# A change to a kernel

A Trainium2 kernel in raw Bass. Each change is traced through the code before it is run; then its result is given, and at the end why.

## The inputs

From the reference program:

~~~python
D_MODEL = 1024
BATCH = 1
SEQ = 1024
DEPTH = 1
MEM_LEN = 256
D_MIX = D_MODEL
SB_HEAD_DIM = 64
SB_WIDTH = D_MIX // 2
SB_HEADS = SB_WIDTH // SB_HEAD_DIM
POOL_WIDTH = D_MIX - SB_WIDTH
POOL_WINDOWS = (2, 4, 8, 16)
POOL_GROUPS = len(POOL_WINDOWS)
POOL_GROUP_DIM = POOL_WIDTH // POOL_GROUPS
IN_COLS = 3 * SB_WIDTH + POOL_WIDTH
Q_BLOCK = 128
MEM_HEADS = 4
MEM_HEAD_DIM = D_MODEL // MEM_HEADS
D_FF = 256 * ((8 * D_MODEL // 3 + 255) // 256)
FFN_RESIDUAL_WEIGHT = 0.5
EPS = 1e-6
kernel_name = "hybrid_stickbreaking_pool_macaron_layer"
_drawn_inputs = setup_inputs
def setup_inputs(seed: int = 0) -> dict:
    key = jax.random.key(seed)
    ks = jax.random.split(key, 24)
    def dense(k, shape, fan_in):
        return jax.random.normal(k, shape, jnp.float32) * fan_in ** -0.5
    def gain(k, shape):
        return 1.0 + 0.02 * jax.random.normal(k, shape, jnp.float32)
    L, D = DEPTH, D_MODEL
    return {
        "x": jax.random.normal(ks[0], (BATCH, SEQ, D), jnp.float32),
        "mem": jax.random.normal(ks[1], (BATCH, MEM_LEN, D), jnp.float32),
        "ffn1_norm": gain(ks[2], (L, D)),
        "ffn1_w_gate": dense(ks[3], (L, D, D_FF), D),
        "ffn1_w_up": dense(ks[4], (L, D, D_FF), D),
        "ffn1_w_down": dense(ks[5], (L, D_FF, D), D_FF),
        "mix_norm": gain(ks[6], (L, D)),
        "w_in": dense(ks[7], (L, D, IN_COLS), D),
        "w_pool": dense(ks[8], (L, POOL_GROUPS, POOL_GROUP_DIM, POOL_GROUP_DIM), POOL_GROUP_DIM),
        "pool_scale": gain(ks[9], (L, POOL_WIDTH)),
        "w_out": dense(ks[10], (L, D_MIX, D), D_MIX),
        "mem_q_norm": gain(ks[11], (L, D)),
        "mem_kv_norm": gain(ks[12], (L, D)),
        "mem_w_q": dense(ks[13], (L, D, D), D),
        "mem_w_kv": dense(ks[14], (L, D, 2 * D), D),
        "mem_w_o": dense(ks[15], (L, D, D), D),
        "ffn2_norm": gain(ks[16], (L, D)),
        "ffn2_w_gate": dense(ks[17], (L, D, D_FF), D),
        "ffn2_w_up": dense(ks[18], (L, D, D_FF), D),
        "ffn2_w_down": dense(ks[19], (L, D_FF, D), D_FF),
        "final_norm": gain(ks[20], (D,)),
    }
def setup_inputs(seed=0):
    import zlib
    import numpy as np
    out = dict(_drawn_inputs(seed))
    spreads = {}
    factors = {'ffn1_norm': 6.43,
     'mix_norm': 4.202,
     'pool_scale': 5.936,
     'mem_q_norm': 8.0,
     'mem_kv_norm': 8.0,
     'ffn2_norm': 22.798,
     'final_norm': 8.691}
    for name, (base, spread) in spreads.items():
        noise = np.random.default_rng([zlib.crc32(name.encode()), seed]).standard_normal(out[name].shape)
        drawn = base * np.exp(spread * noise) if base else spread * noise
        out[name] = __import__('jax').numpy.asarray(drawn.astype(out[name].dtype))
    for name, factor in factors.items():
        out[name] = (out[name] * factor).astype(out[name].dtype)
    return out
~~~

## The kernel

This version passes the check below. Parts that the changes do not touch are left out, as marked.

~~~python
from contextlib import ExitStack
import concourse.bass as bass
from concourse import mybir
ALU = mybir.AluOpType
ACT = mybir.ActivationFunctionType
F32 = mybir.dt.float32
F32R = mybir.dt.float32r
AX_X = mybir.AxisListType.X
P = 128
HALF = 512
EPS = 1e-6
POOL_WINDOWS = (2, 4, 8, 16)
PAD = max(POOL_WINDOWS)
def layer_program(nc, x, mem, ffn1_norm, ffn1_w_gate, ffn1_w_up, ffn1_w_down, mix_norm, w_in, w_pool,
                  pool_scale, w_out, mem_q_norm, mem_kv_norm, mem_w_q, mem_w_kv, mem_w_o,
                  ffn2_norm, ffn2_w_gate, ffn2_w_up, ffn2_w_down, final_norm, out):
    _, SEQ, D = x.shape
    MEM = mem.shape[1]
    F = ffn1_w_gate.shape[2]
    DC = D // P
    TC = SEQ // P
    HT = HALF // P
    FC = F // P
    PAIRS = FC // 2
    MC = MEM // P
    SBW = D // 2
    HEADS = SBW // 64
# ... lines 28 to 31 left out
    NG = len(POOL_WINDOWS)
# ... lines 33 to 37 left out
    with ctx:
        def sb(name, shape, dt=F32, into=ctx):
            return into.enter_context(nc.sbuf_tensor(name, shape, dt))
        def sem(name):
            return ctx.enter_context(nc.semaphore(name))
        ARENA = 220
        def at(kib, name, shape, dt=F32):
            with ExitStack() as scope:
                if kib:
                    sb(f"gap_{name}", [P, kib * 256], F32, scope)
                return sb(name, shape, dt, scope)
        def laid(kib, *sets):
            made = {}
# ... lines 51 to 60 left out
        QC = DC // 2
        xT = at(0, "xT", [P, DC, SEQ])
# ... lines 63 to 102 left out
        gain_all = at(82, "gain_all", [P, D])
        squares = [at(place, f"sq_{place}", [P, 2, HALF]) for place in (94, 86)]
        sums_sq = [at(place, f"ssq_{place}", [P, SEQ]) for place in (98, 90)]
# ... lines 106 to 111 stand in the diff
                    [("wa_hi", [P, 2, DC, P], F32R), ("wa_lo", [P, 2, DC, P], F32R),
                     ("wa_raw", [P, 2, DC, P], F32)],
                    [("q_stack", [P, 2, SEQ], F32R), ("k_hi2", [P, 2, SEQ], F32R),
                     ("k_lo2", [P, 2, SEQ], F32R)],
# ... lines 116 to 142 left out
        wb_hi, wb_lo = r1["wb_hi"], r1["wb_lo"]
        wb_raw = at(94, "wb_raw", [P, 2, DC, P])
# ... lines 145 to 151 left out
        memT_hi, memT_lo, mem_rows, mem_tmp, mem_sq = (
# ... lines 153 to 159 left out
        wp_raw, wp_hi, wp_lo = r4["wp_raw"], r4["wp_hi"], r4["wp_lo"]
# ... lines 161 to 166 left out
        ones = sb("ones", [P, P])
        gains = sb("gains", [P, 5 * DC + NG])
        recip_count = sb("recip_count", [P, PAD])
# ... lines 170 to 174 left out
        mvar = sb("mvar", [P, 8, MC])
        fstat = sb("fstat", [P, 8, TC])
        q_spill_hi = nc.dram_tensor("q_spill_hi", [SBW, SEQ], F32).ap()
        q_spill_lo = nc.dram_tensor("q_spill_lo", [SBW, SEQ], F32).ap()
        k_spill_hi = nc.dram_tensor("k_spill_hi", [SBW, SEQ], F32).ap()
# ... lines 180 to 186 stand in the diff
        s_row_sq = sem("s_row_sq")
        s_xt_ps = sem("s_xt_ps")
        s_xt, s_xt_a = sem("s_xt"), sem("s_xt_a")
        s_sq, s_ssq, s_tot, s_var, s_std = sem("s_sq"), sem("s_ssq"), sem("s_tot"), sem("s_var"), sem("s_std")
        s_chain, s_diag, s_bc = sem("s_chain"), sem("s_diag"), sem("s_bc")
# ... lines 192 to 222 left out
        HOME = {"c11": "c11", "c21": "s6", "c12": "s1", "c22": "s7"}
# ... lines 224 to 312 left out
        def added_last(r, g, j, into):
            before = [h for h in range(g) if (j, into) in ADDS_2[h]]
# ... lines 315 to 326 left out
        a_half = sem("a_half")
# ... lines 328 to 342 stand in the diff
        b_out, b_ehi, b_free = sem("b_out"), sem("b_ehi"), sem("b_free")
        s_mem_in, s_mem_sq, s_mem_chain, s_mem_scaled = (
            sem("s_mem_in"), sem("s_mem_sq"), sem("s_mem_chain"), sem("s_mem_scaled"))
# ... lines 346 to 361 left out
        X_BY_ACT, X_BY_DVE, X_BANKS = (6, 2, 7, 4, 5), (0, 1, 3), (1, 3, 4, 5)
        SQ_ORDER = {3: (5, 4, 6, 7, 0, 1, 2, 3)}
        def tok(half):
            return slice(half * HALF, (half + 1) * HALF)
        def cols(w, n):
            return w[:, n * P:(n + 1) * P].rearrange("(c p) m -> p c m", p=P)
        def wide_cols(w, n):
            rows = slice((n % 2) * D // 2, (n % 2 + 1) * D // 2)
            return w[rows, (n // 2) * 2 * P:(n // 2 + 1) * 2 * P].rearrange("(e p) m -> p e m", p=P)
        def wide(buf, slot):
            return buf[:, slot].rearrange("p c m -> p (c m)").rearrange("p (e m) -> p e m", m=2 * P)
# ... lines 373 to 376 left out
        def plain(ap):
            return ap.bitcast(F32)
# ... lines 379 to 384 left out
        for half in range(2):
# ... lines 386 to 392 left out
        for n, (kind, j) in enumerate(A_TILES):
# ... lines 394 to 411 left out
        A_PROJ = len(a_units)
# ... lines 413 to 417 left out
        for kind, _, _ in a_units:
            a_slot.append(slot)
            slot = 1 - slot if kind in ("q", "k") else slot
        a_bank, a_after, a_hi_of, ring, holds = [], [], [], 0, {}
        for k, (kind, j, part) in enumerate(a_units):
            if kind == "v":
                bank = (part + 4) % TC
            else:
                bank, ring = 4 + ring, (ring + 1) % 4
            a_after.append(holds.get(bank, 0))
            holds[bank] = k + 1
            if bank < 4:
                z_banks_free = k + 1
# ... lines 431 to 448 stand in the diff
        for h in range(MHEADS):
            B_STEPS += [("S", 0, h)] + tiles("q1", HD * h, HD * h + 1) + [("T", 0, h)]
            B_STEPS += tiles("q1", HD * h + 1, HD * (h + 1)) + [("PV", 0, h)]
        for h in range(MHEADS):
            B_STEPS += [("S", 1, h)] + tiles("o0", HD * h, HD * h + 1) + [("T", 1, h)]
            B_STEPS += tiles("o0", HD * h + 1, HD * (h + 1)) + [("PV", 1, h)]
        B_STEPS += tiles("o1", 0, 1) + [("tot", 6)] + tiles("o1", 1, 2) + [("bc", 6)]
        for j in range(2, DC - 2):
            B_STEPS += xn_steps(6, 2 * j - 4, 2 * j - 2) + tiles("o1", j, j + 1)
        B_STEPS += [("ffn",)] + tiles("o1", DC - 2, DC)
# ... lines 459 to 468 stand in the diff
                b_hi_of[k] = n_hi
                n_hi += step[0] == "PV" or step[1] not in ADDS
            n_units += made
        def pv_step(w):
            return ("PV", w // MHEADS, w % MHEADS)
        M = HEADS * TC
        W = M // 4
# ... lines 476 to 484 left out
        for m in range(M):
            i, first = tile_at(m)[1], (z_bank[-1][1] % 4 if m else 0)
            z_bank.append((first, first + i // 4 + 1))
            z_free_after.append(max([holds.get(b, -1) + 1 for b in range(*z_bank[m])]))
            holds.update((b, m) for b in range(*z_bank[m]))
        assert all(end <= 4 for _, end in z_bank)
        STILL_BANK = a_bank[A_PROJ + 4]
        TURN_BANKS = [b for b in (4, 5, 6) if b != STILL_BANK]
        assert STILL_BANK != 7
        def turns(m):
            i = tile_at(m)[1]
            return [(turns_before[m] + n, TURN_BANKS[(turns_before[m] + n) % 2], 4 * n, min(4 * n + 4, i + 1))
                    for n in range(i // 4 + 1)]
        turn_of = [(m, first) for m in range(M) for _, _, first, _ in turns(m)]
        def by_dve(m, first):
            return tile_at(m)[1] >= 4 and first == 0 and m % 4 != 0
        def copied(m, dve):
            return sum(by_dve(k, first) == dve for k, first in turn_of if k <= m)
        def turned(nth):
            m, first = turn_of[nth]
            if by_dve(m, first):
                return s_aT_dve, copied(m, True)
            return s_aT, sum(not by_dve(k, f) for k, f in turn_of[:nth + 1])
        def aT_part(buf, m, lo_, hi_):
            h, i = tile_at(m)
# ... lines 510 to 515 stand in the diff
            return (p,)
        EARLY = {5: 0, 4: 1, 3: 2}
# ... lines 518 to 527 left out
        def _(sp):
# ... lines 529 to 613 left out
            def stack_load(h):
# ... lines 615 to 623 left out
                for to, lower, upper in ((q_stack, q_spill_hi, q_spill_lo), (k_hi2, k_spill_hi, k_spill_hi),
                                         (k_lo2, k_spill_lo, k_spill_lo)):
                    sp.dma_start(plain(to[slot][0:64, g]), lower[rows, :]).then_inc(s_stack[slot][g], 16)
                    sp.dma_start(plain(to[slot][64:P, g]), upper[rows, :]).then_inc(s_stack[slot][g], 16)
# ... lines 628 to 634 stand in the diff
                        to_hi, to_lo = (q_spill_hi, q_spill_lo) if kind == "q" else (k_spill_hi, k_spill_lo)
                        sp.wait_ge(a_free, k + 1)
                        slot = a_slot[k]
                        sp.dma_start(to_hi[j * P:(j + 1) * P, tok(half)],
                                     plain(stage_hi[:, slot])).then_inc(s_spill[slot], 16)
                        sp.dma_start(to_lo[j * P:(j + 1) * P, tok(half)],
                                     plain(stage_lo[:, slot])).then_inc(s_spill[slot], 16)
                if n < len(A_TILES):
# ... lines 643 to 645 left out
                    if kind == "v":
                        src, to = v_rows(wi[:, a_column["v"]:], j), v_wide(wa_raw, n % 2)
                    else:
                        src, to = cols(wi, a_column[kind] // P + j), wa_raw[:, n % 2]
                    sp.dma_start(to, src).then_inc(a_in[n % 2], 16)
# ... lines 651 to 664 stand in the diff
                    for c in range(MC):
                        sp.dma_start(mem_rows[:, c, :], mem[0, c * P:(c + 1) * P, :]).then_inc(s_mem_in, 16)
                if kind == "o1" and j == 2:
                    sp.wait_ge(s_S, 2 * MHEADS)
                    sp.wait_ge(b_free, b_first[pv_step(2 * MHEADS - 1)] + HD)
# ... lines 670 to 684 left out
        def _(pool):
            pool.memset(ident[:], 0.0).then_inc(s_const, 1)
            pool.wait_ge(s_const, 1)
            pool.affine_select(out=ident[:], in_=ident[:], compare_op=ALU.not_equal, fill=1.0, base=0,
# ... lines 689 to 695 stand in the diff
                    pool.wait_ge(p1_in[m % 2], 32 * (PAIRS * r + m // 2 + 1))
                if p == 3:
# ... lines 698 to 711 left out
            def fold(r, m, k):
                made = made_in[m % 2]
# ... lines 714 to 740 left out
            def sum_squares(q, c):
# ... lines 742 to 750 left out
                else:
                    pool.wait_ge(s_ssq, nth)
                    pool.tensor_tensor(total, total, sq[:, nth % 2], ALU.add).then_inc(s_ssq, 1)
# ... lines 754 to 756 left out
                    sum_squares(q, c)
# ... lines 758 to 768 stand in the diff
                if g:
# ... lines 770 to 799 left out
        def _(pe):
            def three(to, w_hi, w_lo, m_hi, m_lo, first, last, joins=False):
                pe.matmul(to, w_lo, m_hi, start=first, stop=False, skip_group_check=joins)
                pe.matmul(to, w_hi, m_lo, start=False, stop=False, skip_group_check=joins)
                return pe.matmul(to, w_hi, m_hi, start=False, stop=last, skip_group_check=joins)
# ... lines 805 to 821 left out
            def pair(ways, ready, norm, together, between={}):
                def chunk(w, d):
                    to, hi, lo, done, half = ways[w]
# ... lines 825 to 857 left out
            def x_turns(lo_, hi_):
                for n in range(lo_, hi_):
                    bank = X_BANKS[n % 4]
# ... lines 861 to 1016 left out
            for step in a_work:
# ... lines 1018 to 1033 left out
                else:
# ... lines 1035 to 1037 left out
                    for t in range(TC):
# ... lines 1039 to 1045 left out
                                       d == 0, d == DC - 1)
                        if j == 3:
# ... lines 1048 to 1054 stand in the diff
                pe.wait_ge(s_pl, k - A_PROJ + 1)
                three(ps[:, a_bank[k], :], wp_hi[:, g, :], wp_lo[:, g, :],
                      pool_hi[(k - A_PROJ) % PLACES], pool_lo[(k - A_PROJ) % PLACES], True, True).then_inc(a_out, 1)
# ... lines 1058 to 1086 left out
            def values(w, part):
                hp, b = group_at(w)
# ... lines 1089 to 1095 left out
                for j in range(part * n // 2, (part + 1) * n // 2):
                    lo = P if j == n - 1 else 0
# ... lines 1098 to 1103 left out
            def tile(step):
# ... lines 1105 to 1114 left out
                if kind == "mv":
                    for t in range(MC):
# ... lines 1117 to 1124 left out
                        if j % 2:
                            mm.then_inc(b_out, 1)
# ... lines 1127 to 1140 stand in the diff
                        mm = three(bank[:, 0:MEM], wb_hi[:, n % 2, d, :], wb_lo[:, n % 2, d, :],
                                   memT_hi[:, d, :], memT_lo[:, d, :], *ends)
                        continue
                    half = int(kind[-1])
                    if kind in ("q0", "q1") and j == 0:
                        pe.wait_ge(s_xn, DC * NTH[4 + half] + d + 1)
# ... lines 1147 to 1154 stand in the diff
                    scores(s)
                if s < len(pool_among):
                    for k in pool_among[s]:
# ... lines 1158 to 1167 stand in the diff
            pe.wait_ge(s_aT, copied(M - 1, False))
            pe.wait_ge(s_aT_dve, copied(M - 1, True))
            pe.wait_ge(s_o_free, W - 4)
# ... lines 1171 to 1243 left out
        def _(act):
            def copy(to, src, scale=1.0):
                return act.activation(to, src, ACT.Copy, scale=scale)
            def square(q, c):
                nth = DC * (q - 2) + c
                if nth >= 2:
                    act.wait_ge(s_ssq, nth - 1)
                chunk = SQ_ORDER[q][c] if q in SQ_ORDER else c
                act.activation(squares[q // 4][:, nth % 2], xT[:, chunk, tok(q % 2)], ACT.Square).then_inc(s_sq, 1)
# ... lines 1253 to 1276 left out
            def second_hi(r, n):
                act.wait_ge(t_b, 8 * r + n + 1)
                to = b12_hi if n < QC else t_hi["B22"]
# ... lines 1280 to 1321 left out
            def silu(r, t, k):
                to = made_in[0][HOME[k]][:]
# ... lines 1324 to 1382 left out
            def row_square(t):
                act.wait_ge(s_x_in[t], 16)
                act.wait_ge(s_row_sq, t + 1)
                act.activation(sq[:].rearrange("p a n -> p (a n)"), x_rows[:, t, :], ACT.Square,
                               accum_out=x_sq[:, t:t + 1]).then_inc(s_row_sq, 1)
# ... lines 1388 to 1457 left out
            def pool_hi_part(k):
                g, half = divmod(k, 2)
                act.wait_ge(s_pooled, g + 1)
                if k >= PLACES:
                    act.wait_ge(a_out, A_PROJ + k - PLACES + 1)
                copy(pool_hi[k % PLACES], pooled[:, g, tok(half)]).then_inc(s_pl_hi, 1)
# ... lines 1464 to 1471 stand in the diff
                    return
                k = step[1]
                kind, j, part = a_units[k]
                bank = ps[:, a_bank[k], :]
                if k == A_PROJ - 2:
                    for part_ in range(PLACES):
                        pool_hi_part(part_)
# ... lines 1479 to 1485 stand in the diff
                elif kind in ("q", "k"):
# ... lines 1487 to 1489 left out
                    copy(stage_hi[:, slot], bank).then_inc(a_ehi, 1)
# ... lines 1491 to 1498 left out
            def b_weight(n):
                act.wait_ge(b_in[n % 2], 16 * (n // 2 + 1))
                if n >= 2:
                    before = B_TILES[n - 2]
# ... lines 1503 to 1509 stand in the diff
                    n = (tile_at(s)[1] + 1) * P
                    act.wait_ge(s_z, s + 1)
                    z = ps[:, slice(*z_bank[s]), :].rearrange("p b n -> p (b n)")[:, 0:n]
# ... lines 1513 to 1534 left out
                if s < len(pool_among):
                    for k in pool_among[s]:
                        empty(("unit", k))
                if s >= OUT_LAG and (s - OUT_LAG) % 4 == 0:
# ... lines 1539 to 1548 stand in the diff
                k = b_first[step]
                if step[0] == "tile":
                    _, kind, j = step
                    if kind == "mk":
                        act.wait_ge(b_out, k + 1)
                        copy(mk_hi[:, j, :], ps[:, 4 + k % 4, 0:MEM]).then_inc(b_ehi, 1)
                    elif kind == "mv" and j % 2:
                        for t in range(MC):
                            act.wait_ge(b_out, k + t + 1)
                            copy(mv_hi[:, t, (j - 1) * P:(j + 1) * P],
                                 ps[:, 4 + (k + t) % 4, 0:2 * P]).then_inc(b_ehi, 1)
                    elif kind in ("q0", "q1"):
                        act.wait_ge(b_out, k + 1)
# ... lines 1562 to 1579 stand in the diff
                        copy(memT_hi[:, c, :], mem_tmp[:, c % 2]).then_inc(s_memT_hi, 1)
                elif step[0] == "ffn":
# ... lines 1582 to 1587 left out
                elif step[0] == "S":
                    w = step[1] * MHEADS + step[2]
                    act.wait_ge(s_nmx, w + 1)
                    for t in range(HT):
                        act.activation(prob[:, w % 2, t, :], ps[:, t // 2, (t % 2) * MEM:(t % 2 + 1) * MEM],
                                       ACT.Exp, scale=MEM_SCALE, bias=mstat[:, w % 2, 1, t:t + 1],
                                       accum_out=mstat[:, w % 2, 2, t:t + 1]).then_inc(s_exp, 1)
# ... lines 1595 to 1638 left out
        def _(dve):
            def lo(to, value, hi):
                return dve.tensor_tensor(to, value, plain(hi), ALU.subtract)
            def newton(ms, root, cols_, chain, base):
                r, t, t2, y = cols_
                dve.reciprocal(r, root).then_inc(chain, 1)
                dve.wait_ge(chain, base + 1)
                dve.tensor_tensor(t, r, r, ALU.mult).then_inc(chain, 1)
                dve.wait_ge(chain, base + 2)
                dve.tensor_tensor(t2, t, ms, ALU.mult).then_inc(chain, 1)
                dve.wait_ge(chain, base + 3)
                dve.tensor_scalar(t, t2, -0.5, 1.5, ALU.mult, ALU.add).then_inc(chain, 1)
                dve.wait_ge(chain, base + 4)
                dve.tensor_tensor(y, r, t, ALU.mult).then_inc(chain, 1)
                dve.wait_ge(chain, base + 5)
# ... lines 1654 to 1766 left out
            def comb(r, m, k):
                made = made_in[m % 2][HOME[k]][:]
# ... lines 1769 to 1845 left out
            def add(r, g, j, into):
                half_d, half = into
                to = xT[:, HT * half_d + j, tok(half)]
# ... lines 1849 to 1944 left out
            def pool_lo_part(k):
                g, half = divmod(k, 2)
                dve.wait_ge(s_pl_hi, k + 1)
                lo(pool_lo[k % PLACES], pooled[:, g, tok(half)], pool_hi[k % PLACES]).then_inc(s_pl, 1)
# ... lines 1949 to 1956 stand in the diff
                    k = step[1]
                    kind, j, part = a_units[k]
                    bank = ps[:, a_bank[k], :]
# ... lines 1960 to 1968 left out
                    elif kind == "v":
                        dve.wait_ge(a_out, k + 1)
                        dve.tensor_copy(v_all[:, part, :], bank).then_inc(a_free, 1)
# ... lines 1972 to 1980 stand in the diff
                    elif kind in ("q", "k"):
                        slot = a_slot[k]
                        if spills[slot]:
                            dve.wait_ge(s_spill[slot], 32 * spills[slot])
                        lo(stage_lo[:, slot], bank, stage_hi[:, slot]).then_inc(a_free, 1)
                        spills[slot] += 1
                else:
# ... lines 1988 to 1994 left out
                    dve.tensor_tensor(head_mean[:, 0:w], sums[:, PAD:PAD + w], recip_count[:, 0:w],
                                      ALU.mult).then_inc(s_dchain, 1)
# ... lines 1997 to 1999 left out
            for c in range(DC):
                xn(3, c)
# ... lines 2002 to 2008 stand in the diff
            def b_weight(n):
                dve.wait_ge(b_hi, n + 1)
                lo(wb_lo[:, n % 2], wb_raw[:, n % 2], wb_hi[:, n % 2]).then_inc(b_lo, 1)
            def stick(m):
                n = (tile_at(m)[1] + 1) * P
                r = rest[:, m % 3, 0:n]
                dve.wait_ge(s_sig, 2 * m + 1)
                dve.tensor_tensor_scan(r[:, ::-1], r[:, ::-1], ps[:, STILL_BANK, 0:1].broadcast_to([P, n]), 1.0,
                                       ALU.mult, ALU.bypass).then_inc(s_scan, 1)
            for s in range(M + OUT_LAG):
                if 0 <= s - STICK_LAG < M:
                    stick(s - STICK_LAG)
# ... lines 2021 to 2027 left out
                if 0 <= m < M:
                    for nth, bank, first, end in turns(m):
# ... lines 2030 to 2034 left out
                        dve.tensor_copy(aT_part(aT, m, first, end),
                                        ps[:, bank, 0:(end - first) * P].rearrange("p (j t) -> p j t", t=P)
                                        ).then_inc(s_aT_dve, 1)
# ... lines 2038 to 2056 stand in the diff
                                          ALU.add).then_inc(b_free, 1)
                    elif kind == "mk":
                        dve.wait_ge(b_ehi, b_hi_of[k] + 1)
                        lo(mk_lo[:, j, :], ps[:, 4 + k % 4, 0:MEM], mk_hi[:, j, :]).then_inc(b_free, 1)
                    elif kind == "mv" and j % 2:
                        for t in range(MC):
                            c256 = slice((j - 1) * P, (j + 1) * P)
                            dve.wait_ge(b_ehi, b_hi_of[k + t] + 1)
                            lo(mv_lo[:, t, c256], ps[:, 4 + (k + t) % 4, 0:2 * P],
                               mv_hi[:, t, c256]).then_inc(b_free, 1)
                    elif kind in ("q0", "q1"):
                        dve.wait_ge(b_ehi, b_hi_of[k] + 1)
# ... lines 2069 to 2083 stand in the diff
                            dve.wait_ge(s_memT_ps, c // 2 * 2 + 2)
                            if c >= 2:
                                dve.wait_ge(s_memT, c - 1)
                            dve.tensor_scalar(mem_tmp[:, c % 2], ps[:, c // 2, c % 2 * MEM:(c % 2 + 1) * MEM],
                                              gains[:, GKV + c:GKV + c + 1], None,
                                              ALU.mult).then_inc(s_memT_tmp, 1)
# ... lines 2090 to 2183 left out
~~~

## The check

Each version is built for the chip and then run in the instruction-level simulator with its race detector on. The run must end, and the outputs must be finite and agree with the reference within bounds. A version can fail by a data race, a semaphore race, a deadlock, NaN or inf, wrong values, a read of memory that it has not written, or a refusal by the build. The simulator fills memory that was never written with NaN and refuses most reads of bytes that still belong to an earlier tile. The race detector takes semaphore waits and drains, with what follows from them, as order. Queue order serves between TensorE's matmuls and transposes, except in the row-tile case below; on another engine it does not order a compute instruction's write after an earlier compute instruction's read, whatever the distance. It also counts as data races, when nothing orders them, two engines on one PSUM bank and 32-partition quadrant, reads included; two matmuls from different row tiles of one tiling mode into one bank and quadrant; and two Pool instructions in which different Q7 cores both read or both write the same 16 partitions, the cores being counted from each operand's start partition. A wait on an engine's compute instruction covers its earlier compute instructions. Most reads of SBUF or PSUM bytes last written under another tensor's name are refused, padding included.

## Change 1, to the kernel above

~~~diff
--- before.py
+++ after.py
@@ -106,6 +106,10 @@
         sq = squares[0]
         a_hi_t = [at(108, "act_hi0", [P, DC, HALF], F32R), at(140, "act_hi1", [P, DC, HALF], F32R)]
         a_lo_t = [at(124, "act_lo0", [P, DC, HALF], F32R), at(156, "act_lo1", [P, DC, HALF], F32R)]
+        pl_hi, pl_lo = at(108, "pl_hi", [P, NG, SEQ], F32R), at(124, "pl_lo", [P, NG, SEQ], F32R)
+        o_hi, o_lo = at(140, "o_hi", [P, QC, SEQ], F32R), at(156, "o_lo", [P, QC, SEQ], F32R)
+        fw_raw = at(106, "fw_raw", [P, QC, P])
+        fw_hi, fw_lo = at(152, "fw_hi", [P, 2, QC, P], F32R), at(168, "fw_lo", [P, 2, QC, P], F32R)
         ident_r = at(68, "ident_r", [P, 2 * P], F32R)[:, 0:P]
         neg = at(69, "neg", [P, 2 * P], F32R)[:, 0:P]
         r1 = laid(70,
@@ -180,7 +184,7 @@
         k_spill_lo = nc.dram_tensor("k_spill_lo", [SBW, SEQ], F32).ap()
         h_spill = nc.dram_tensor("h_spill", [2, F, HALF], F32).ap()
         ps = ctx.enter_context(nc.psum_tensor("ps", [P, 8, HALF], F32))
-        s_const, s_counts = sem("s_const"), sem("s_counts")
+        s_const = sem("s_const")
         s_rows_in = sem("s_rows_in")
         s_gains_ps, s_gains = sem("s_gains_ps"), sem("s_gains")
         s_x_in = [sem(f"s_x_in{t}") for t in range(TC)]
@@ -328,15 +332,16 @@
         a_out, a_ehi, a_free = sem("a_out"), sem("a_ehi"), sem("a_free")
         s_wsum, s_pooled, s_pads, s_pchain, s_dchain = (
             sem("s_wsum"), sem("s_pooled"), sem("s_pads"), sem("s_pchain"), sem("s_dchain"))
-        s_wp_in, s_wp_hi, s_wp = sem("s_wp_in"), sem("s_wp_hi"), sem("s_wp")
+        s_mw_in, s_mw_hi, s_mw_lo = sem("s_mw_in"), sem("s_mw_hi"), sem("s_mw_lo")
         s_pl_hi, s_pl = sem("s_pl_hi"), sem("s_pl")
         s_spill = [sem("s_spill0"), sem("s_spill1")]
         s_stack = [[sem(f"s_stack{n}{g}") for g in range(2)] for n in range(2)]
         s_z, s_sig, s_scan = sem("s_z"), sem("s_sig"), sem("s_scan")
-        s_neg, s_ident_r = sem("s_neg"), sem("s_ident_r")
+        s_ident_r = sem("s_ident_r")
         s_a = sem("s_a")
         s_aT_ps, s_aT, s_aT_dve = sem("s_aT_ps"), sem("s_aT"), sem("s_aT_dve")
         s_o, s_o_hi, s_o_free = sem("s_o"), sem("s_o_hi"), sem("s_o_free")
+        f_out, f_add = sem("f_out"), sem("f_add")
         b_in = [sem("b_in0"), sem("b_in1")]
         b_hi, b_lo = sem("b_hi"), sem("b_lo")
         b_half = sem("b_half")
@@ -431,18 +436,17 @@
             a_bank.append(bank)
             a_hi_of.append(sum(u[0] not in ("u", "v") for u in a_units[:k]))
         mem_k, mem_v = mem_w_kv[0][:, 0:D], mem_w_kv[0][:, D:2 * D]
-        b_source = {"out0": w_out[0], "out1": w_out[0], "mk": mem_k, "q0": mem_w_q[0], "q1": mem_w_q[0],
+        b_source = {"mk": mem_k, "q0": mem_w_q[0], "q1": mem_w_q[0],
                     "o0": mem_w_o[0], "o1": mem_w_o[0]}
         def tiles(kind, lo, hi):
             return [("tile", kind, j) for j in range(lo, hi)]
         def xn_steps(q, lo, hi):
             return [("xn", q, c) for c in range(lo, hi)]
-        B_STEPS = tiles("out0", 0, 1) + [("mem_rms",)] + tiles("out0", 1, 3) + [("memT",)] + tiles("out0", 3, DC)
+        B_STEPS = tiles("out0", 0, 2) + [("memT",)] + tiles("out0", 2, QC)
         for j in range(0, DC, 2):
             B_STEPS += tiles("mk", j, j + 2) + [("tot", 4)] * (j == 0)
-            B_STEPS += tiles("out1", j, j + 1) + [("bc", 4)] * (j == 0)
-            B_STEPS += tiles("mv", j, j + 2) + xn_steps(4, j, j + 1)
-            B_STEPS += tiles("out1", j + 1, j + 2) + xn_steps(4, j + 1, j + 2)
+            B_STEPS += tiles("out1", j // 2, j // 2 + 1) + [("bc", 4)] * (j == 0)
+            B_STEPS += tiles("mv", j, j + 2) + xn_steps(4, j, j + 2)
         B_STEPS += tiles("q0", 0, 1) + [("tot", 5)] + tiles("q0", 1, 2) + [("bc", 5)]
         for j in range(2, DC):
             B_STEPS += xn_steps(5, *((2 * j - 4, 2 * j - 2) if j < 4 else (j, j + 1))) + tiles("q0", j, j + 1)
@@ -459,10 +463,15 @@
         B_TILES = [step for step in B_STEPS if step[0] == "tile"]
         b_tile = {step: n for n, step in enumerate(B_TILES)}
         ADDS = ("out0", "out1", "o0", "o1")
+        PAIRED = ("out0", "out1")
+        def tiles_made(step):
+            return 2 if step[1] in PAIRED else 1
         b_first, b_hi_of, n_units, n_hi = {}, {}, 0, 0
         for step in B_STEPS:
             b_first[step] = n_units
             made = {"PV": HD, "tile": 1}.get(step[0], 0)
+            if step[0] == "tile":
+                made = tiles_made(step)
             if step[:2] == ("tile", "mv"):
                 made = MC * (step[2] % 2)
             for k in range(n_units, n_units + made):
@@ -510,6 +519,26 @@
             first = AT_FIRST[i // 2] + h % 2 * (i // 2 * 2 + 2)
             return buf[:, first + lo_:first + hi_, (m % 2) * P:(m % 2 + 1) * P]
         STICK_LAG, TURN_LAG, VALUE_LAG, OUT_LAG = 1, 4, 9, 11
+        PIECES = ((0, 342), (342, 684), (684, 1024))
+        FILLS = DC * len(PIECES)
+        FILL_FROM, FILL_STEPS = TURN_LAG + 1, 2
+        def fills_at(step):
+            n = step - FILL_FROM
+            each = QC // FILL_STEPS
+            return range(each * n, each * (n + 1)) if 0 <= n < FILL_STEPS * FILLS else ()
+        def fill_done(step):
+            n = step - FILL_FROM + 1
+            return n // FILL_STEPS - 1 if n > 0 and n % FILL_STEPS == 0 and n <= FILL_STEPS * FILLS else None
+        FILL_TILE_STEPS = FILL_STEPS * len(PIECES)
+        def fill_weight_at(step):
+            if step == 2:
+                return 0
+            j, off = divmod(step, FILL_TILE_STEPS)
+            return j if off == 0 and 1 <= j < DC else None
+        def fill_out(u):
+            j, part = divmod(u, len(PIECES))
+            first, end = PIECES[part]
+            return j, first, end
         def next_splits(m, p):
             if m == NM - 1:
                 return ()
@@ -628,7 +657,7 @@
             for n in range(len(A_TILES) + 4):
                 if n == 4:
                     sp.wait_ge(p2_step, stepped(0, STEPS - 1))
-                    sp.dma_start(wp_raw[:], w_pool[0].rearrange("g p m -> p g m")).then_inc(s_wp_in, 16)
+                    sp.dma_start(wp_raw[:], w_pool[0].rearrange("g p m -> p g m")).then_inc(s_mw_in, 16)
                 for k, (kind, j, half) in enumerate(a_units[:A_PROJ]):
                     if n >= 4 and n != 5 and kind in ("q", "k") and (
                             k < 4 if n == 4 else A_TILES[n - 4] == (kind, j)):
@@ -651,14 +680,26 @@
                 if n == len(A_TILES) - 1:
                     stack_load(0)
                     stack_load(1)
+            def fill_load(j):
+                if j == 0:
+                    sp.wait_ge(s_bc, 4)
+                else:
+                    sp.wait_ge(s_mw_lo, j + 1)
+                sp.dma_start(fw_raw[:], w_out[0][SBW:D, j * P:(j + 1) * P].rearrange("(c p) m -> p c m", p=P)
+                             ).then_inc(s_mw_in, 16)
+            fill_load(0)
             for h in range(2, HEADS):
                 stack_load(h)
+                for j in {3: (1, 2, 3), 5: (4, 5), 7: (6, 7)}.get(h, ()):
+                    fill_load(j)
             sp.wait_ge(s_z, M - 2 * TC)
             for n, (_, kind, j) in enumerate(B_TILES):
                 if n >= 2:
                     sp.wait_ge(b_lo, n - 1)
                 if kind == "mv":
                     sp.dma_start(wide(wb_raw, n % 2), wide_cols(mem_v, j)).then_inc(b_in[n % 2], 16)
+                elif kind in PAIRED:
+                    sp.dma_start(wide(wb_raw, n % 2), wide_cols(w_out[0], 2 * j)).then_inc(b_in[n % 2], 16)
                 else:
                     sp.dma_start(wb_raw[:, n % 2], cols(b_source[kind], j)).then_inc(b_in[n % 2], 16)
                 if n == 1:
@@ -689,7 +730,7 @@
                                pattern=[[-1, P]], channel_multiplier=1).then_inc(s_const, 1)
             pool.memset(ones[:], 1.0).then_inc(s_const, 1)
             for t in range(PAD):
-                pool.memset(recip_count[:, t:t + 1], 1.0 / (t + 1)).then_inc(s_counts, 1)
+                pool.memset(recip_count[:, t:t + 1], 1.0 / (t + 1)).then_inc(s_const, 1)
             def left_sum(r, m, p):
                 to, n = st_at(m, p), nth_sum(r, m, p)
                 if p == 5:
@@ -758,11 +799,10 @@
             pool.wait_ge(p2_step, stepped(0, STEPS - 1))
             for buf in (u, s0, s1):
                 pool.memset(buf[:, 0:PAD], 0.0).then_inc(s_pads, 1)
-            pool.memset(plain(neg), 0.0).then_inc(s_neg, 1)
-            pool.wait_ge(s_neg, 1)
+            pool.memset(plain(neg), 0.0).then_inc(s_pads, 1)
+            pool.wait_ge(s_pads, 4)
             pool.affine_select(out=neg, in_=plain(neg), compare_op=ALU.is_gt, fill=-2.0 ** 100, base=0,
-                               pattern=[[-1, P]], channel_multiplier=1).then_inc(s_neg, 1)
-            pool.wait_ge(s_pads, 3)
+                               pattern=[[-1, P]], channel_multiplier=1).then_inc(s_pads, 1)
             links = 0
             for g, w in enumerate(POOL_WINDOWS):
                 pool.wait_ge(a_free, u_done[g])
@@ -1048,7 +1088,7 @@
                             mm.then_inc(a_out, 1)
                     if j < 3:
                         mm.then_inc(a_half, 1)
-            pe.wait_ge(s_wp, 1)
+            pe.wait_ge(s_mw_lo, 1)
             def pool_map(k):
                 _, g, half = a_units[k]
                 a_emptied(k)
@@ -1127,14 +1167,38 @@
                     if j % 2 == 0:
                         mm.then_inc(b_half, 1)
                     return
+                if kind in PAIRED:
+                    half = int(kind[-1])
+                    def stick_part(i, d):
+                        cols_ = slice(i * P, (i + 1) * P)
+                        return three(ps[:, 4 + (k + i) % 4, :], wide(wb_hi, n % 2)[:, d, cols_],
+                                     wide(wb_lo, n % 2)[:, d, cols_], o_hi[:, d, tok(half)], o_lo[:, d, tok(half)],
+                                     d == 0, d == QC - 1)
+                    if n == 0:
+                        for i in range(2):
+                            if i:
+                                pe.wait_ge(s_aT, copied(M - 1, False))
+                                pe.wait_ge(s_aT_dve, copied(M - 1, True))
+                            for d in range(QC - 1):
+                                stick_part(i, d)
+                        pe.wait_ge(s_o_free, W - 1)
+                        for i in range(2):
+                            stick_part(i, QC - 1).then_inc(b_out, 1)
+                        return
+                    for i in range(2):
+                        if n == 1 and i:
+                            pe.wait_ge(s_o_free, W)
+                        if k + i >= 4:
+                            pe.wait_ge(b_free, k + i - 3)
+                        for d in range(QC):
+                            mm = stick_part(i, d)
+                        mm.then_inc(b_out, 1)
+                    return
                 if k >= 4:
                     pe.wait_ge(b_free, k - 3)
                 bank = ps[:, 4 + k % 4, :]
-                order = [*range(DC // 2, DC), *range(DC // 2)] if kind == "out0" else range(DC)
-                for d in order:
-                    ends = d == order[0], d == order[-1]
-                    if n < 2 and d == DC // 2 - 1:
-                        pe.wait_ge(s_o_free, W - 1 + n)
+                for d in range(DC):
+                    ends = d == 0, d == DC - 1
                     if kind == "o1" and j == 0 and d == HD * (MHEADS - 1):
                         pe.wait_ge(b_free, b_first[pv_step(2 * MHEADS - 1)] + HD)
                     if kind == "mk":
@@ -1147,8 +1211,20 @@
                     mm = three(bank, wb_hi[:, n % 2, d, :], wb_lo[:, n % 2, d, :],
                                a_hi_t[half][:, d, :], a_lo_t[half][:, d, :], *ends)
                 mm.then_inc(b_out, 1)
+            def fill(n):
+                u, c = divmod(n, QC)
+                j, first, end = fill_out(u)
+                if c == 0:
+                    if first == 0:
+                        pe.wait_ge(s_mw_lo, j + 2)
+                    if u:
+                        pe.wait_ge(f_add, u)
+                mm = three(ps[:, STILL_BANK, 2:2 + end - first], fw_hi[:, j % 2, c, :], fw_lo[:, j % 2, c, :],
+                           pl_hi[:, c, first:end], pl_lo[:, c, first:end], c == 0, c == QC - 1)
+                if c == QC - 1:
+                    mm.then_inc(f_out, 1)
             pe.wait_ge(a_free, z_banks_free)
-            pe.wait_ge(s_neg, 2)
+            pe.wait_ge(s_pads, 5)
             pe.wait_ge(s_ident_r, 1)
             for s in range(M + OUT_LAG):
                 if s < M:
@@ -1158,10 +1234,13 @@
                         pool_map(k)
                 if s == TURN_LAG:
                     pe.wait_ge(a_free, len(a_units))
+                for n in fills_at(s):
+                    fill(n)
                 if 0 <= s - TURN_LAG < M:
                     turn(s - TURN_LAG)
                 if s == M + 4:
                     pe.wait_ge(s_scan, M)
+                    pe.wait_ge(f_add, FILLS)
                     tile(B_STEPS[0])
                 if VALUE_LAG <= s < M + VALUE_LAG and (s - VALUE_LAG) % 4 < 2:
                     values(*divmod(s - VALUE_LAG, 4))
@@ -1464,8 +1543,8 @@
             spills = [0, 0]
             def empty(step):
                 if step == ("split", 4):
-                    act.wait_ge(s_wp_in, 16)
-                    copy(wp_hi[:], wp_raw[:]).then_inc(s_wp_hi, 1)
+                    act.wait_ge(s_mw_in, 16)
+                    copy(wp_hi[:], wp_raw[:]).then_inc(s_mw_hi, 1)
                 if step[0] == "split":
                     a_weight(step[1])
                 if step[0] != "unit":
@@ -1479,7 +1558,7 @@
                 if kind not in ("u", "v"):
                     act.wait_ge(a_out, k + 1)
                 if kind == "pool":
-                    copy(a_hi_t[part][:, DC // 2 + j, :], bank,
+                    copy(pl_hi[:, j, tok(part)], bank,
                          scale=gains[:, GP + j:GP + j + 1]).then_inc(a_ehi, 1)
                     if k - A_PROJ + PLACES < 2 * NG:
                         pool_hi_part(k - A_PROJ + PLACES)
@@ -1503,7 +1582,7 @@
                     if before[1] == "mv" and before[2] % 2 == 0:
                         act.wait_ge(b_half, before[2] // 2 + 1)
                     else:
-                        act.wait_ge(b_out, b_first[before] + (MC if before[1] == "mv" else 1))
+                        act.wait_ge(b_out, b_first[before] + (MC if before[1] == "mv" else tiles_made(before)))
                 copy(wb_hi[:, n % 2], wb_raw[:, n % 2]).then_inc(b_hi, 1)
             for s in range(M + OUT_LAG):
                 if s < M:
@@ -1539,10 +1618,26 @@
                     w = (s - OUT_LAG) // 4
                     hp, b = group_at(w)
                     act.wait_ge(s_o, w + 1)
-                    copy(a_hi_t[b // 2][:, hp, b % 2 * 2 * P:(b % 2 + 1) * 2 * P],
+                    copy(o_hi[:, hp, b * 2 * P:(b + 1) * 2 * P],
                          ps[:, 7, (w % 2) * 2 * P:(w % 2 + 1) * 2 * P]).then_inc(s_o_hi, 1)
+                j = fill_weight_at(s)
+                if j is not None:
+                    act.wait_ge(s_mw_in, 16 * (j + 2))
+                    if j >= 2:
+                        act.wait_ge(f_out, len(PIECES) * (j - 1))
+                    copy(fw_hi[:, j % 2], fw_raw[:]).then_inc(s_mw_hi, 1)
+                if s in (M - 4, M - 3):
+                    c = s - (M - 4)
+                    act.wait_ge(s_mem_in, 16 * MC)
+                    if c:
+                        act.wait_ge(s_mem_sq, c)
+                    act.activation(mem_sq[:], mem_rows[:, c, :], ACT.Square,
+                                   accum_out=mvar[:, 0, c:c + 1]).then_inc(s_mem_sq, 1)
                 if s == M:
                     b_weight(0)
+                elif s == M + 1:
+                    act.wait_ge(s_mem_chain, 1)
+                    act.activation(mvar[:, 2, :], mvar[:, 1, :], ACT.Sqrt).then_inc(s_mem_sq, 1)
                 elif s == M + 3:
                     b_weight(1)
             for step in B_STEPS:
@@ -1562,18 +1657,13 @@
                         copy(mq_hi[:, j, :], ps[:, 4 + k % 4, :]).then_inc(b_ehi, 1)
                     if b_tile[step] + 2 < len(B_TILES):
                         b_weight(b_tile[step] + 2)
-                    if kind in ADDS:
+                    if kind in PAIRED:
+                        for i in range(2):
+                            act.wait_ge(b_free, k + i + 1)
+                            square(4 + int(kind[-1]), 2 * j + i)
+                    elif kind in ADDS:
                         act.wait_ge(b_free, k + 1)
-                        square((4 if kind[:-1] == "out" else 6) + int(kind[-1]), j)
-                elif step[0] == "mem_rms":
-                    act.wait_ge(s_mem_in, 16 * MC)
-                    for c in range(MC):
-                        if c:
-                            act.wait_ge(s_mem_sq, c)
-                        act.activation(mem_sq[:], mem_rows[:, c, :], ACT.Square,
-                                       accum_out=mvar[:, 0, c:c + 1]).then_inc(s_mem_sq, 1)
-                    act.wait_ge(s_mem_chain, 1)
-                    act.activation(mvar[:, 2, :], mvar[:, 1, :], ACT.Sqrt).then_inc(s_mem_sq, 1)
+                        square(6 + int(kind[-1]), j)
                 elif step[0] == "memT":
                     for c in range(DC):
                         act.wait_ge(s_memT_tmp, c + 1)
@@ -1949,8 +2039,8 @@
             spills = [0, 0]
             def empty(step):
                 if step == ("split", 4):
-                    dve.wait_ge(s_wp_hi, 1)
-                    lo(wp_lo[:], wp_raw[:], wp_hi[:]).then_inc(s_wp, 1)
+                    dve.wait_ge(s_mw_hi, 1)
+                    lo(wp_lo[:], wp_raw[:], wp_hi[:]).then_inc(s_mw_lo, 1)
                 if step[0] == "split":
                     a_weight(step[1])
                 elif step[0] == "unit":
@@ -1972,9 +2062,9 @@
                     else:
                         dve.wait_ge(a_ehi, a_hi_of[k] + 1)
                     if kind == "pool":
-                        to = a_lo_t[part][:, DC // 2 + j, :]
+                        to = pl_lo[:, j, tok(part)]
                         dve.scalar_tensor_tensor(out=to, in0=bank, scalar=gains[:, GP + j:GP + j + 1],
-                                                 in1=plain(a_hi_t[part][:, DC // 2 + j, :]), op0=ALU.mult,
+                                                 in1=plain(pl_hi[:, j, tok(part)]), op0=ALU.mult,
                                                  op1=ALU.subtract).then_inc(a_free, 1)
                         if k - A_PROJ + PLACES < 2 * NG:
                             pool_lo_part(k - A_PROJ + PLACES)
@@ -2002,7 +2092,7 @@
                 if c == XN3_FIRST:
                     for step in a_empty[:2]:
                         empty(step)
-            dve.wait_ge(s_counts, PAD)
+            dve.wait_ge(s_const, 3 + PAD)
             dve.wait_ge(s_pads, 3)
             for step in a_empty[2:]:
                 empty(step)
@@ -2038,19 +2128,47 @@
                 if s > OUT_LAG and (s - OUT_LAG - 1) % 4 == 0:
                     w = (s - OUT_LAG - 1) // 4
                     hp, b = group_at(w)
-                    cols_ = slice(b % 2 * 2 * P, (b % 2 + 1) * 2 * P)
+                    cols_ = slice(b * 2 * P, (b + 1) * 2 * P)
                     dve.wait_ge(s_o_hi, w + 1)
-                    lo(a_lo_t[b // 2][:, hp, cols_], ps[:, 7, (w % 2) * 2 * P:(w % 2 + 1) * 2 * P],
-                       a_hi_t[b // 2][:, hp, cols_]).then_inc(s_o_free, 1)
-                if s == M + 1:
+                    lo(o_lo[:, hp, cols_], ps[:, 7, (w % 2) * 2 * P:(w % 2 + 1) * 2 * P],
+                       o_hi[:, hp, cols_]).then_inc(s_o_free, 1)
+                unit = fill_done(s)
+                if unit is not None:
+                    j, first, end = fill_out(unit)
+                    dve.wait_ge(f_out, unit + 1)
+                    dve.tensor_tensor(xT[:, j, first:end], ps[:, STILL_BANK, 2:2 + end - first], xT[:, j, first:end],
+                                      ALU.add).then_inc(f_add, 1)
+                j = fill_weight_at(s - 1)
+                if j is not None:
+                    dve.wait_ge(s_mw_hi, j + 2)
+                    lo(fw_lo[:, j % 2], fw_raw[:], fw_hi[:, j % 2]).then_inc(s_mw_lo, 1)
+                if s == M - 1:
+                    dve.wait_ge(s_mem_sq, MC)
+                    dve.tensor_scalar(mvar[:, 1, :], mvar[:, 0, :], 1.0 / D, EPS, ALU.mult,
+                                      ALU.add).then_inc(s_mem_chain, 1)
+                elif s == M + 1:
                     b_weight(0)
                 elif s == M + 4:
                     b_weight(1)
+                elif s == M + 5:
+                    dve.wait_ge(s_mem_sq, MC + 1)
+                    newton(mvar[:, 1, :], mvar[:, 2, :], [mvar[:, i, :] for i in (3, 4, 5, 6)], s_mem_chain, 1)
+                    for c in range(MC):
+                        dve.tensor_scalar(mem_rows[:, c, :], mem_rows[:, c, :], mvar[:, 6, c:c + 1], None,
+                                          ALU.mult).then_inc(s_mem_scaled, 1)
             for step in B_STEPS:
                 k = b_first[step]
                 if step[0] == "tile":
                     _, kind, j = step
-                    if kind in ADDS:
+                    if kind in PAIRED:
+                        half = int(kind[-1])
+                        if k == 0:
+                            dve.wait_ge(f_add, FILLS)
+                        for i in range(2):
+                            dve.wait_ge(b_out, k + i + 1)
+                            dve.tensor_tensor(xT[:, 2 * j + i, tok(half)], ps[:, 4 + (k + i) % 4, :],
+                                              xT[:, 2 * j + i, tok(half)], ALU.add).then_inc(b_free, 1)
+                    elif kind in ADDS:
                         half = int(kind[-1])
                         dve.wait_ge(b_out, k + 1)
                         dve.tensor_tensor(xT[:, j, tok(half)], ps[:, 4 + k % 4, :], xT[:, j, tok(half)],
@@ -2069,15 +2187,6 @@
                         lo(mq_lo[:, j, :], ps[:, 4 + k % 4, :], mq_hi[:, j, :]).then_inc(b_free, 1)
                     if b_tile[step] + 2 < len(B_TILES):
                         b_weight(b_tile[step] + 2)
-                elif step[0] == "mem_rms":
-                    dve.wait_ge(s_mem_sq, MC)
-                    dve.tensor_scalar(mvar[:, 1, :], mvar[:, 0, :], 1.0 / D, EPS, ALU.mult,
-                                      ALU.add).then_inc(s_mem_chain, 1)
-                    dve.wait_ge(s_mem_sq, MC + 1)
-                    newton(mvar[:, 1, :], mvar[:, 2, :], [mvar[:, i, :] for i in (3, 4, 5, 6)], s_mem_chain, 1)
-                    for c in range(MC):
-                        dve.tensor_scalar(mem_rows[:, c, :], mem_rows[:, c, :], mvar[:, 6, c:c + 1], None,
-                                          ALU.mult).then_inc(s_mem_scaled, 1)
                 elif step[0] == "memT":
                     for c in range(DC + 1):
                         if c < DC:
~~~

### Trace

1. Hunks in order.
- Buffers: `pl_hi` 108–124 KiB, `pl_lo` 124–140, `o_hi` 140–156, `o_lo` 156–172, `fw_raw` 106–108, `fw_hi` 152–156, `fw_lo` 168–172.
- Semaphores: `s_counts` joins `s_const`; `s_wp_*` becomes `s_mw_*`; `s_neg` joins `s_pads`; `f_out` and `f_add` are new.
- `B_STEPS`: out0/out1 become four paired tiles each, two outputs per tile; `mem_rms` goes.
- `b_first` counts two per paired tile.
- `PIECES`, `fills_at`, `fill_done`, `fill_weight_at`, `fill_out`: 24 units of four chunks.
- SP: `fill_load`, and wide loads for the paired tiles.
- Pool: renamed increments.
- PE: `stick_part`, and `fill` into `ps[:, STILL_BANK, 2:...]`.
- ACT: pool output to `pl_hi`, stick output to `o_hi`, `fw_hi` copies, memory squares at s = 60 and 61, root at 65.
- DVE: the matching low parts, the fill adds into `xT`, memory scaling moved into the main loop.

2. Constants: D = SEQ = 1024, DC = 8, QC = 4, M = 64, W = 16, MC = 2. `fill_weight_at` gives j = 0 at step 2 and j at step 6j for 1 to 7. `fills_at(5)` = 0, 1; `fills_at(6)` = 2, 3; the last is step 52 with 94, 95. `fill_done` gives unit 0 at step 6, unit 10 at 26, unit 23 at 52. The widest piece is 342 columns at offset 2, ending at 344 of 512, inside one bank.

3. Does `fw_hi` collide with `o_hi`? Chunk 3 of `o_hi` is 152–156 KiB, exactly `fw_hi`; chunk 3 of `o_lo` is `fw_lo`. If head pair 3 is groups 12 to 15, its first output is written at ACT step 11 + 48 = 59, after `act.wait_ge(s_o, 13)`. The PE `values` work for group 12 is at steps 57 and 58, behind the last fill at 52. That wait covers the earlier fills, and the fills waited on `s_mw_lo`, which covers the DVE reads. It closes.

4. Does `pl_hi` overwrite live activations? It covers all of `act_hi0`. Pool units have k ≥ A_PROJ and ACT does `act.wait_ge(a_out, k + 1)`; PE issues them after all projections. The Trainium skill states that matmuls complete in program order, so the projection reads are over. It closes.

5. Can the weight loads hang or mix on `s_mw_in`? `fill_load(j)` waits `s_mw_lo >= j + 1`, meaning w_pool and weights 0 to j−1 are split, so one load is in flight and `fw_raw` is free. ACT wants 16(j + 2): 32 for j = 0, 48 for j = 1, 144 for j = 7. The w_pool load was consumed at split 4, and SP's later spills wait on `a_free` counts from beyond that. SP loads 1, 2, 3 after `stack_load(3)`; load 3 waits for DVE step 13. Whether `stack_load(3)` waits on an early tile is in left-out lines. No cycle appears in the printed lines.

6. Is weight slot j % 2 free? For j = 2 at step 12 ACT waits `f_out >= 3`. Unit 2 ends at PE step 10. DVE writes `fw_lo` after `s_mw_hi >= 4`, which follows that ACT wait. It closes; for j = 7 the wait is 18, reached at step 42. ACT runs its unit 17 weight wait after PE has been able to issue steps up to 42, and PE there needs weight 6 only. Scores 42 are issued ahead of it. No cycle.

7. Who else uses the fill bank? The new write is
`mm = three(ps[:, STILL_BANK, 2:2 + end - first], ...)`.
The DVE scan reads the same bank:
`dve.tensor_tensor_scan(..., ps[:, STILL_BANK, 0:1].broadcast_to([P, n]), 1.0, ALU.mult, ALU.bypass)`.
The columns are disjoint (0 against 2 and up), and all four quadrants are shared. The PSUM page of the Trainium skill says a TensorE write and a VectorE read collide by bank and quadrant even at different addresses, and the check counts this. Does a wait keep them apart?

8. Take the first trip. DVE step s runs `stick(s - 1)`. PE step 5 issues `scores(5)`, `fill(0)`, `fill(1)`, then `turn(1)`. At u = 0 the fill waits only `s_mw_lo >= 2`, reached by DVE at step 3, when at most `stick(2)` has run. `stick(4)`, at DVE step 5, waits `s_sig >= 9`, which comes from ACT after `s_z >= 5`, i.e. after `scores(4)`. `scores(4)` is before `fill(0)` on PE. So that wait places `stick(4)` after nothing in fill 0, and fill 0 waits for nothing after `stick(4)`.

9. Take a middle trip, u = 10, PE steps 25 and 26. Its first chunk waits `f_add >= 10`. Unit 9's add is at DVE step 24, behind `stick(23)`. `stick(24)` at DVE step 25 and `stick(25)` at step 26 are not covered. Their `s_sig` waits trace to `scores(24)` and `scores(25)`. `fill(40)` and `fill(41)` follow `scores(25)`, so neither direction is fixed for `stick(24)`. The second half, `fill(42)` and `fill(43)`, adds no wait at all. Last trip, u = 23, steps 51 and 52: the same with `stick(50)` and `stick(51)`.

10. Can another PE wait supply the order? PE step s has only passed `turn(s - 5)` before its fills, which needs tile s − 5 finished, not scan s − 1. The body of `scores` is left out; its bank reuse is by `z_free_after`, which concerns the readers of older z banks. A scores wait on scan s − 1 would be needed, and nothing printed shows one. Elsewhere the code does guard the bank: before the first B tile, `pe.wait_ge(s_scan, M)`. `fill` has no counterpart. DVE turn copies may order an earlier fill before a later scan, but not `fill` at s against `stick(s - 1)`.

11. Do the matmuls spoil column 0? `start=True` clears bits over the bank, not data, so the scanned column keeps its finite value. The values would stand; only the bank sharing is at fault.

12. Paired tiles: tile 0 uses banks 4 and 5, tile 1 banks 6 and 7. Bank 7 holds the last stick outputs, and `if n == 1 and i: pe.wait_ge(s_o_free, W)` covers it. From k = 4 on, `b_free >= k + i - 3` covers reuse. `f_add >= FILLS` precedes tile 0. These close.

13. Memory scaling: ACT squares at 60, 61; DVE mean at 63 waits `s_mem_sq >= 2`; root at 65 waits the chain; Newton at 69 waits 3. The `s_mem_chain` base of 1 agrees. Where `mem_sq` lies is left out.

14. `s_const` reaches 3 + 16, all from Pool, and the DVE waits for 19. `s_pads` reaches 5, with the memset of `neg` waited at 4. Both close.

15. Ranking: the only fault found is the PE write of `STILL_BANK` against the DVE scan read of it, unordered from step 5 through the fill period. The forecast is a PSUM bank conflict reported as a data race. The residual doubt is a left-out wait inside `scores`.

Verdict before the run: it fails with a data race (chance of passing: 13 in 100).

### Result

The version failed with a data race.

~~~text
PsumBankConflict: PSUM bank conflict (core 0): PE WRITE(ps) and the earlier DVE READ(ps) both use PSUM bank 4, partitions 0-31, and nothing orders them: the earlier instruction is DVE instruction #752 and engine PE is only synchronized with DVE instructions through #750.
Prior Instruction I-18482 : DVE TensorScalarPtr wait:S[s_sig]>=9 out=[dt.float32@rest_set+1919:[[3072, 128], [-1, 896]]] in=[dt.float32@rest_set+1919:[[3072, 128], [-1, 896]], 1, dt.float32@ps_set+2048:[[4096, 128], [0, 896]]] op0=AluOpType.mult reverse0=False op1=AluOpType.bypass reverse1=False apply_transpose=False is_tensor_scalar_addr=False is_scalar_tensor_tensor=True is_tensor_tensor_scan=True negate_second_output=False  update:S[s_scan]++1
Current Instruction I-6351 :  PE Matmult wait:S[s_mw_lo]>=2 out=[dt.float32@ps_set+2050:[[4096, 128], [1, 342]]] in=[dt.float32r@pl_hi_set:[[4096, 128], [1, 342]], dt.float32r@fw_lo_set:[[1024, 128], [1, 128]]] start_tensor_calc=True stop_tensor_calc=False tile_size=(128, 128) tile_position=(0, 0) 
~~~

## Trying a fix

Step 8 found it: I-18482, waiting `s_sig>=9`, is `stick(4)` reading bank 4; I-6351, waiting `s_mw_lo>=2`, is `fill(0)`. The repair must remove the shared bank or order both directions. `ALU.bypass` ignores the operand, so SBUF `ones` serves without a wait.

~~~diff
--- before.py
+++ after.py
@@ -2104,5 +2104,5 @@
                 r = rest[:, m % 3, 0:n]
                 dve.wait_ge(s_sig, 2 * m + 1)
-                dve.tensor_tensor_scan(r[:, ::-1], r[:, ::-1], ps[:, STILL_BANK, 0:1].broadcast_to([P, n]), 1.0,
+                dve.tensor_tensor_scan(r[:, ::-1], r[:, ::-1], ones[:, 0:1].broadcast_to([P, n]), 1.0,
                                        ALU.mult, ALU.bypass).then_inc(s_scan, 1)
             for s in range(M + OUT_LAG):
~~~

All scans leave the fill bank, covering every unit; `s_const >= 3 + PAD` puts the memset of `ones` before them, and both inputs start at partition 0. Fill adds remain ordered by `f_out` and `f_add`. No semaphore count changes, so no new deadlock arises. The main doubt is a fault hidden behind the first one, likely the placement of `mem_sq` and `mem_rows` against buffers still used at steps 60 to 69, which left-out lines decide. Chance of passing: 72 in 100.

The patched version passed the check.

The run confirms that with the scans off PSUM the check finds no conflict and no second fault; it ran in the simulator, not on a chip. The patch cures the fault: `fill` and `stick` no longer share a bank. It adds no wait and gives up nothing of the change. The other place to mend is the order, by waits that keep `fill` and the scans apart in both directions; a move of the output of `fill` would not do alone, since banks 0 to 3 hold z tiles, 5 and 6 the turns and 7 the stick outputs. The forecast's doubt about `mem_sq` and `mem_rows` was a guess at left-out lines and did not come true.

## Why change 1 failed

One PSUM bank and quadrant at any address is the unit, reads included; this stands in the check, the message and the Trainium skill's PSUM page. Before the change the loop had no `fill`; which pool units `pool_map` writes there is left out (`pool_among`), but that version passed. On a chip, if the accesses overlap, that page gives `PSUM_COLLISION`, status 1004, and mostly wrong reads, here of an operand that `ALU.bypass` ignores (not run).

The trace in hindsight. The forecast was right. Steps 7 and 8 decided it, and step 8 named the very pair. One statement is false: step 5 says that `fill_load(j)` waits `s_mw_lo >= j + 1`, but for j = 0 the code waits `s_bc >= 4` instead; this has no part in the fault. Step 11's "The values would stand" argues only from bits and data at rest; for overlapping accesses it needs the further point that the scan ignores the operand it reads from the bank, and no chip run shows it. The patched version's pass with `ones` agrees with `ALU.bypass` discarding that operand, in the simulator only. Step 10 rested on the left-out body of `scores`; the message settles that nothing there orders `stick(4)` before `fill(0)`. Step 3 assumed the group order, and step 5 left `stack_load(3)` open; the pass of the patched version shows no fault at either but does not print those lines. Step 9's later pairs are likely, not shown one by one.

To carry over. When a change gives a PSUM bank a new matmul writer, list every other engine's read or write of that bank in the same quadrants, dummy or broadcast operands at other columns included, and find the waits that order each against the new write.
